# A change to a kernel

A Trainium2 kernel in raw Bass. Each change is traced through the code before it is run; then its result is given, and at the end why.

## The inputs

From the reference program:

~~~python
D_MODEL = 1024
BATCH = 1
SEQ = 512
DEPTH = 2
N_MIXERS = 2
N_A = (DEPTH + 1) // 2
N_B = DEPTH // 2
A_HEADS = 16
A_KV_HEADS = 4
A_GROUP = A_HEADS // A_KV_HEADS
A_HEAD_DIM = 64
A_QKV = A_HEADS * A_HEAD_DIM + 2 * A_KV_HEADS * A_HEAD_DIM
WINDOW = 128
BLK = 128
B_HEADS = 16
Q_LORA = 384
KV_LORA = 256
NOPE_DIM = 64
ROPE_DIM = 32
V_DIM = 64
B_IN = Q_LORA + KV_LORA + ROPE_DIM
ROPE_THETA = 10000.0
D_FF = int(math.ceil(8 * D_MODEL / 3 / 256) * 256)
EPS = 1e-6
NEG = -1e30
kernel_name = "hybrid_swa_sink_alibi_mla_swiglu_encoder"
_drawn_inputs = setup_inputs
def setup_inputs(seed: int = 0) -> dict:
    key = jax.random.key(seed)
    ks = jax.random.split(key, 20)
    def w(k, shape, fan_in):
        return jax.random.normal(k, shape, jnp.float32) * (fan_in ** -0.5)
    def gain(k, shape):
        return 1.0 + 0.02 * jax.random.normal(k, shape, jnp.float32)
    x = jax.random.normal(ks[0], (BATCH, SEQ, D_MODEL), jnp.float32)
    offset = jax.random.randint(ks[1], (BATCH, 1), 0, 1024, dtype=jnp.int32)
    positions = offset + jnp.arange(SEQ, dtype=jnp.int32)[None, :]
    return {
        "x": x,
        "positions": positions,
        "norm_mix": gain(ks[2], (DEPTH, D_MODEL)),
        "norm_ffn": gain(ks[3], (DEPTH, D_MODEL)),
        "a_w_qkv": w(ks[4], (N_A, D_MODEL, A_QKV), D_MODEL),
        "a_sink": 0.5 * jax.random.normal(ks[5], (N_A, A_HEADS), jnp.float32),
        "a_w_o": w(ks[6], (N_A, A_HEADS * A_HEAD_DIM, D_MODEL), A_HEADS * A_HEAD_DIM),
        "b_w_in": w(ks[7], (N_B, D_MODEL, B_IN), D_MODEL),
        "b_g_q": gain(ks[8], (N_B, Q_LORA)),
        "b_g_kv": gain(ks[9], (N_B, KV_LORA)),
        "b_w_uq": w(ks[10], (N_B, Q_LORA, B_HEADS * (NOPE_DIM + ROPE_DIM)), Q_LORA),
        "b_w_ukv": w(ks[11], (N_B, KV_LORA, B_HEADS * (NOPE_DIM + V_DIM)), KV_LORA),
        "b_w_o": w(ks[12], (N_B, B_HEADS * V_DIM, D_MODEL), B_HEADS * V_DIM),
        "ffn_w_gu": w(ks[13], (DEPTH, D_MODEL, 2 * D_FF), D_MODEL),
        "ffn_w_down": w(ks[14], (DEPTH, D_FF, D_MODEL), D_FF),
        "final_norm": gain(ks[15], (D_MODEL,)),
    }
def setup_inputs(seed=0):
    import zlib
    import numpy as np
    out = dict(_drawn_inputs(seed))
    spreads = {}
    factors = {'norm_mix': 5.948,
     'norm_ffn': 2.866,
     'a_sink': 5.193,
     'b_g_q': 8.0,
     'b_g_kv': 8.0,
     'final_norm': 2.86}
    for name, (base, spread) in spreads.items():
        noise = np.random.default_rng([zlib.crc32(name.encode()), seed]).standard_normal(out[name].shape)
        drawn = base * np.exp(spread * noise) if base else spread * noise
        out[name] = __import__('jax').numpy.asarray(drawn.astype(out[name].dtype))
    for name, factor in factors.items():
        out[name] = (out[name] * factor).astype(out[name].dtype)
    return out
~~~

## The kernel

This version passes the check below. Parts that the changes do not touch are left out, as marked.

~~~python
from contextlib import ExitStack
import numpy as np
import concourse.bass as bass
from concourse import mybir
F32 = mybir.dt.float32
F32R = mybir.dt.float32r
I32 = mybir.dt.int32
ALU = mybir.AluOpType
ACT = mybir.ActivationFunctionType
AX_X = mybir.AxisListType.X
P = 128
D = 1024
KD = D // P
T = 512
NT = T // P
# ... lines 16 to 81 left out
        m, e = np.frexp(rest)
        part = float(np.ldexp(np.floor(m * 2048.0), int(e) - 11))
        parts.append(part)
        rest -= part
    return parts
def build(nc, x, positions, norm_mix, norm_ffn, a_w_qkv, a_sink, a_w_o, b_w_in, b_g_q, b_g_kv,
          b_w_uq, b_w_ukv, b_w_o, ffn_w_gu, ffn_w_down, final_norm, out):
    ctx = ExitStack()
    with ctx:
        place = {"at": (nc.sbuf_base + 63) // 64 * 64}
        top = nc.sbuf_usable_end
        def tile_at(name, shape, dtype, offset):
            size = 4 * int(np.prod(shape[1:]))
            assert offset + size <= top, (name, offset + size, top)
            return nc.alloc_sbuf_tensor_at(name, shape, dtype, offset=offset), offset + (size + 31) // 32 * 32
        def tile(name, shape, dtype=F32):
            t, place["at"] = tile_at(name, shape, dtype, place["at"])
            return t
        def region(start, specs):
            tiles, at = [], start
            for name, shape, dtype in specs:
                t, at = tile_at(name, shape, dtype, at)
                tiles.append(t)
            return tiles
        h = tile("h", [P, KD, T])
        x_hi = tile("x_hi", [P, KD, T], F32R)
        x_lo = tile("x_lo", [P, KD, T], F32R)
        ot_start = place["at"]
        ot_hi = tile("ot_hi", [P, KD, T], F32R)
        ot_lo = tile("ot_lo", [P, KD, T], F32R)
        scratch_size = 90 * 1024 + 512
        scratch = place["at"]
        place["at"] += scratch_size
        w_raw = [tile(f"w_raw{s}", [P, SLOT]) for s in range(2)]
        w_hi = [tile(f"w_hi{s}", [P, SLOT], F32R) for s in range(2)]
        w_lo = [tile(f"w_lo{s}", [P, SLOT], F32R) for s in range(2)]
        ident = tile("ident", [P, P])
        ones = tile("ones", [P, 2])
        rs_t = tile("rs_t", [P, T])
        rs_n = tile("rs_n", [P, 8])
        ms_n = tile("ms_n", [P, 3, 8])
        gains = tile("gains", [P, 4, KD, 1])
        g_q = tile("g_q", [P, QL // P])
        g_kv = tile("g_kv", [P, KVL // P])
        minus_sink = tile("minus_sink", [P, HEADS])
        q_gain = tile("q_gain", [P, HEADS // 2])
        sink_in = tile("sink_in", [P, HEADS])
        stat = tile("stat", [P, 3, 8])
        sums_n = tile("sums_n", [P, 8])
        lat_stat = tile("lat_stat", [P, 4, 8])
        q_scale = tile("q_scale", [P, NT])
        cos_n = tile("cos_n", [P, NT, ROPE])
# ... lines 134 to 139 stand in the diff
            region(scratch, [
                ("q_tmp", [P, 2, T], F32), ("aq_hi", [P, 2, 2, T], F32R), ("aq_lo", [P, 2, 2, T], F32R),
                ("ks_hi", [P, 2, T], F32R), ("ks_lo", [P, 2, T], F32R),
                ("kx_hi", [P, 2, T], F32R), ("kx_lo", [P, 2, T], F32R),
                ("s_a", [P, 2, HG, SA], F32),
                ("apt_hi", [P, 2, 3, T], F32R), ("apt_lo", [P, 2, 3, T], F32R),
                ("av", [P, NT, GROUPS, 2 * HD], F32R), ("oa_tmp", [P, 2 * P], F32), ("oa_sum", [P, 2 * P], F32),
                ("spare_hi", [P, W_COLS], F32R), ("spare_lo", [P, W_COLS], F32R)])
        near = [tile_at(f"near{qb}", [P, 3 * P], F32, scratch + scratch_size + qb * 4 * SLOT + 4 * W_COLS)[0]
                for qb in range(NT)]
        (k_f,) = region(scratch + 36 * 1024, [("k_f", [P, 2, T], F32)])
        q_raw0, q_raw1, q_hi0, q_hi1, q_lo0, q_lo1 = region(scratch + 49184, [
            ("q_raw0", [P, W_COLS], F32), ("q_raw1", [P, W_COLS], F32),
            ("q_hi0", [P, W_COLS], F32R), ("q_hi1", [P, W_COLS], F32R),
            ("q_lo0", [P, W_COLS], F32R), ("q_lo1", [P, W_COLS], F32R)])
        q01_raw, q01_hi, q01_lo = (q_raw0, q_raw1), (q_hi0, q_hi1), (q_lo0, q_lo1)
        pos_k, pos_q, dist_i = region(ot_start + 16 * 1024, [
            ("pos_k", [P, T], I32), ("pos_q", [P, NT], I32), ("dist_i", [P, NT, 3 * P], I32)])
        pos_r, pos_f, inv_f, ang, turns, turns_hi, half_sin = region(scratch + 44 * 1024, [
            ("pos_r", [P, NT], I32), ("pos_f", [P, NT], F32), ("inv_f", [P, 16], F32), ("ang", [P, NT, 16], F32),
            ("turns", [P, NT, 16], F32), ("turns_hi", [P, NT, 16], F32), ("half_sin", [P, NT, 16], F32)])
        f_hi, f_lo, gate_t, gate_s, hid = region(ot_start, [
            ("f_hi", [P, HALF, T], F32R), ("f_lo", [P, HALF, T], F32R),
            ("gate_t", [P, T], F32), ("gate_s", [P, T], F32), ("hid", [P, T], F32)])
        sq1, ss1, h_fin, g_fin = region(scratch + 48 * 1024, [
            ("sq1", [P, 2, T], F32), ("ss1", [P, T], F32),
            ("h_fin", [P, 2, T], F32), ("g_fin", [P, KD, P], F32)])
        (out_n,) = region(x_start, [("out_n", [P, NT, D], F32)])
        bq_hi, bq_lo, bk_hi, bk_lo = region(x_start, [
            ("bq_hi", [P, HG, T], F32R), ("bq_lo", [P, HG, T], F32R),
            ("bk_hi", [P, HG, T], F32R), ("bk_lo", [P, HG, T], F32R)])
        cq_hi, cq_lo, ckv_hi, ckv_lo, q_n, bv, o_tmp, o_sum, s_b, bpt_hi, bpt_lo, rope_a = region(scratch, [
            ("cq_hi", [P, QL // P, T], F32R), ("cq_lo", [P, QL // P, T], F32R),
            ("ckv_hi", [P, KVL // P, T], F32R), ("ckv_lo", [P, KVL // P, T], F32R),
            ("q_n", [P, NT, HG * QK], F32),
            ("bv", [P, NT, HG, 2 * HD], F32R), ("o_tmp", [P, T], F32), ("o_sum", [P, T], F32),
            ("s_b", [P, 2, HG, T], F32),
            ("bpt_hi", [P, 2, NT, T], F32R), ("bpt_lo", [P, 2, NT, T], F32R),
            ("rope_a", [P, T], F32)])
        krope_t = ss1
        rope_b = rs_t
        lat, lat_sq = region(scratch + 54 * 1024, [("lat", [P, NT, B_IN], F32), ("lat_sq", [P, QL], F32)])
        banks = [ctx.enter_context(nc.psum_tensor(f"bank{i}", [P, T], F32)) for i in range(8)]
        lat_banks = [banks[b] for b in (0, 1, 2, 3, 4, 5, 2, 5)]
        first_q_banks = [banks[b] for b in (0, 6, 7, 1)]
        def sem(name):
# ... lines 186 to 191 stand in the diff
        oa_read = sem("oa_read")
        oa_rounded = sem("oa_rounded")
        q01_in = [sem("q0_in"), sem("q1_in")]
        q01_hi_ready = sem("q01_hi_ready")
        q01_ready = sem("q01_ready")
        q01_used = sem("q01_used")
        k_f_ready = sem("k_f_ready")
        k_hi_half = sem("k_hi_half")
        k_lo_half = sem("k_lo_half")
        ks_ready = sem("ks_ready")
        kx_in = sem("kx_in")
        v_done = sem("v_done")
        a_read = sem("a_read")
        q_tmp_ready = sem("q_tmp_ready")
        gfin_in = sem("gfin_in")
        w_in = [sem(f"w_in{i}") for i in range(2)]
        w_hi_ready = sem("w_hi_ready")
        w_ready = sem("w_ready")
        w_used = sem("w_used")
        pool_consts = sem("pool_consts")
        vec_consts = sem("vec_consts")
        q_gain_ready = sem("q_gain_ready")
        near_p = sem("near_p")
        near_v = sem("near_v")
        tab_v = sem("tab_v")
        tab_a = sem("tab_a")
        proj_done = sem("proj_done")
        proj_free = sem("proj_free")
        q_out_ready = sem("q_out_ready")
        pt_done = sem("pt_done")
        pt_hi_ready = sem("pt_hi_ready")
        pt_free = sem("pt_free")
        s_done = sem("s_done")
        o_done = sem("o_done")
        o_hi_ready = sem("o_hi_ready")
        o_free = sem("o_free")
        o_read = sem("o_read")
        o_rounded = sem("o_rounded")
        x_sq_ready = sem("x_sq_ready")
        h_act = sem("h_act")
        h_dve = sem("h_dve")
        x_hi_ready = sem("x_hi_ready")
        x_ready = sem("x_ready")
        sq_ready = sem("sq_ready")
        ss_ready = sem("ss_ready")
        st_done = sem("st_done")
        ms_ready = sem("ms_ready")
        rms_n = sem("rms_n")
        rs_step = sem("rs_step")
        rs_n_ready = sem("rs_n_ready")
        rs_spread = sem("rs_spread")
        q_hi_ready = sem("q_hi_ready")
# ... lines 244 to 280 left out
            return ap.bitcast(F32)
        third_block = {C_WOA: (spare_hi[:], spare_lo[:]),
                       C_WOB: tuple(t[:].rearrange("p k t -> p (k t)")[:, 0:W_COLS] for t in (cq_hi, cq_lo))}
        def raw_part(s, cols, kv):
            w = w_raw[s][:, 0:cols]
            return w if not kv else w.rearrange("p (b c d) -> p b c d", c=2, d=HD)
        def split_part(w, s, cols, kv):
            w = w[s][:, 0:cols]
            return w if not kv else w.rearrange("p (c b d) -> p b c d", c=2, d=HD)
        class Norm:
            def __init__(self, number, gain, block_sem, block_base, tiles, sums, o_index):
                self.number, self.gain, self.base = number, gain, KD * number
                self.block_sem, self.block_base = block_sem, block_base
                self.sq, self.ss = tiles
                self.sums, self.o_index = sums, o_index
        K_ORDER = [6, 7, 4, 5, 0, 1, 2, 3]
        LAST = KD - 1
        T_HALVES = (slice(0, T // 2), slice(T // 2, T))
        OUT_HALVES = (slice(0, D // 2), slice(D // 2, D))
        LAST_BANKS, LAST_TURNS = (7, 6), (4, 2)
        late_sums = (banks[0][:, 0:4], banks[1][:, 0:4])
        K_HALVES = ((slice(W_COLS // 2, W_COLS), slice(0, W_COLS // 2)),
                    (slice(0, W_COLS // 2), slice(W_COLS // 2, W_COLS)))
        K_ROUNDS = ((slice(W_COLS // 2, W_COLS * 3 // 4), slice(W_COLS * 3 // 4, W_COLS), slice(0, W_COLS // 2)),
                    K_HALVES[1])
        X_ORDER = [2, 0, 1, 3, 4, 5, 6, 7]
        later = (sq1, ss1)
        U_DOWN0 = U_FFN0 + C_HALF + 2 * HALF
        U_DOWN1 = U_FFN1 + C_HALF + 2 * HALF
        norms = [
            Norm(0, 0, None, None, (None, None), sums_n[:], O_NORM0),
            Norm(1, 2, proj_free, U_WOA, later, banks[4][:, 0:8], O_NORM1),
            Norm(2, 1, proj_free, U_DOWN0, later, banks[0][:, 0:8], None),
            Norm(3, 3, proj_free, U_WOB, later, banks[4][:, 0:8], O_NORM3),
            Norm(4, None, proj_free, U_DOWN1, later, banks[5][:, 0:8], None)]
        qkv_v = a_w_qkv[0].rearrange("(k p) (j n) -> p k j n", p=P, n=P)
        v_v = a_w_qkv[0].rearrange("(k p) n -> p k n", p=P)
        wo_v = [w[0].rearrange("(k p) (m n) -> p k m n", p=P, n=P) for w in (a_w_o, b_w_o)]
        gu_v = [ffn_w_gu[i].rearrange("(k p) (j n) -> p k j n", p=P, n=P) for i in range(2)]
        down_v = [ffn_w_down[i].rearrange("(k p) (m n) -> p k m n", p=P, n=P) for i in range(2)]
        in_v = b_w_in[0].rearrange("(k p) n -> p k n", p=P)
        uq_v = b_w_uq[0].rearrange("(k p) (g n) -> p k g n", p=P, n=HG * QK)
        ukv_v = b_w_ukv[0].rearrange("(k p) (g n) -> p k g n", p=P, n=HG * 2 * HD)
        block = ctx.enter_context(nc.Block())
        @block.sync
        def _(sp):
            def load(c2, s, src, cols):
                if not (isinstance(c2, int) and c2 == 0):
                    wait(sp, w_ready, 2 * c2 + s - 1)
                dst = w_raw[s][:, 0:src.shape[1] * cols].rearrange("p (k n) -> p k n", n=cols)
                sp.dma_start(dst, src).then_inc(w_in[s], 16)
# ... lines 332 to 341 stand in the diff
                sp.dma_start(q01_raw[i][:].rearrange("p (k n) -> p k n", n=P), qkv_v[:, :, i, :]).then_inc(q01_in[i], 16)
            sp.dma_start(pos_k[:], positions[0].partition_broadcast(P)).then_inc(near_in, 16)
            with nc.allow_non_contiguous_dma(reason="positions by partition"):
                sp.dma_start(pos_q[:], positions[0].rearrange("(t p) -> p t", p=P)).then_inc(near_in, 16)
            sp.dma_start(sink_in[:], a_sink[0].partition_broadcast(P)).then_inc(near_in, 16)
            for s in range(2):
                load(C_V // 2, s, v_v[:, 4 * s:4 * s + 4, (HEADS + GROUPS) * HD:], GROUPS * HD)
            for i, g in enumerate((norm_mix[1], norm_ffn[0], norm_ffn[1])):
                load_gain(i + 1, g, small_in)
            with nc.allow_non_contiguous_dma(reason="gains by partition"):
                sp.dma_start(g_q[:], b_g_q[0].rearrange("(k p) -> p k", p=P)).then_inc(small_in, 16)
                sp.dma_start(g_kv[:], b_g_kv[0].rearrange("(k p) -> p k", p=P)).then_inc(small_in, 16)
            sp.wait_ge(ks_ready, 2)
            for src, dst in ((ks_hi, kx_hi), (ks_lo, kx_lo)):
                for half in range(2):
                    there, here = slice((1 - half) * HD, (2 - half) * HD), slice(half * HD, (half + 1) * HD)
                    sp.dma_start(f(dst[there, :, :]), f(src[here, :, :])).then_inc(kx_in, 16)
            for g in range(1, GROUPS):
                for s in range(2):
                    load(C_Q // 2 + g - 1, s, qkv_v[:, :, 2 * g + s, :], P)
            def load_wo(layer, c0):
                with sp.Fori(0, KD // 2) as i:
                    for s in range(2):
                        load(c0 // 2 + i, s, wo_v[layer][:, :, 2 * i + s, :], P)
            def load_ffn(layer, c0):
                for half in range(2):
                    c2 = c0 // 2 + half * C_HALF // 2
                    with sp.Fori(0, HALF) as j:
                        load(c2 + j, 0, gu_v[layer][:, :, half * HALF + j, :], P)
                        load(c2 + j, 1, gu_v[layer][:, :, FB + half * HALF + j, :], P)
                    with sp.Fori(0, KD // 2) as i:
                        for s in range(2):
                            load(c2 + HALF + i, s,
                                 down_v[layer][:, half * HALF:(half + 1) * HALF, 2 * i + s, :], P)
            load_wo(0, C_WOA)
            sp.wait_ge(w_used, C_WOA + 1)
            with nc.allow_non_contiguous_dma(reason="positions by partition"):
                sp.dma_start(pos_r[:], positions[0].rearrange("(t p) -> p t", p=P)).then_inc(pos_in, 16)
            load_ffn(0, C_FFN0)
            for i in range(4):
                load(C_LAT // 2 + i // 2, i % 2, in_v[:, 2 * i:2 * i + 2, :], B_IN)
            with sp.Fori(0, GROUPS) as g:
                load(C_B // 2 + g, 0, uq_v[:, :, g, :], HG * QK)
                load(C_B // 2 + g, 1, ukv_v[:, :, g, :], HG * 2 * HD)
            load_wo(1, C_WOB)
            sp.wait_ge(w_used, C_WOB + 1)
            sp.dma_start(g_fin[:], final_norm.rearrange("(k n) -> k n", n=P).partition_broadcast(P)) \
                .then_inc(gfin_in, 16)
            load_ffn(1, C_FFN1)
            ov = out[0].rearrange("(t p) d -> p t d", p=P)
            for t in range(2):
                sp.wait_ge(out_ready[t], 1)
                sp.dma_start(ov[:, t, :], out_n[:, t, :]).then_inc(out_sent, 16)
            for piece, cols in enumerate(OUT_HALVES):
                for t in (2, 3):
                    sp.wait_ge(out_ready[t % 2], 2 + piece)
                    sp.dma_start(ov[:, t, cols], out_n[:, t, cols]).then_inc(out_sent, 16)
            sp.wait_ge(out_sent, 16 * (2 + 4))
        @block.gpsimd
        def _(pool):
# ... lines 402 to 417 left out
            pool.memset(ident[:], 0.0).then_inc(pool_consts, 1)
            pool.wait_ge(pool_consts, 1)
            pool.affine_select(out=ident[:], in_=ident[:], compare_op=ALU.not_equal, fill=1.0, base=0,
# ... lines 421 to 655 left out
                    normalise(hd + 1, 3)
                    b_w_hi(g + 1, 1)
                    b_w_rest(g + 1, 1)
                    hd = HG * g + 2
                    normalise(hd + 1, 0)
                    b_w_hi(g + 2, 0)
                    normalise(hd + 1, 1)
                    normalise(hd + 1, 2)
                    normalise(hd + 1, 3)
                    b_w_rest(g + 2, 0)
                    o_split((hd - 1) // 2)
                    hd = HG * g + 3
                    normalise(hd + 1, 0)
                    normalise(hd + 1, 1)
                    normalise(hd + 1, 2)
                    normalise(hd + 1, 3)
                else:
                    hd = HG * g + 1
                    b_w_hi(g + 1, 1)
                    normalise(hd + 1, 0)
                    normalise(hd + 1, 1)
                    normalise(hd + 1, 2)
                    normalise(hd + 1, 3)
                    b_w_rest(g + 1, 1)
                    hd = HG * g + 2
                    normalise(hd + 1, 0)
                    normalise(hd + 1, 1)
                    normalise(hd + 1, 2)
                    normalise(hd + 1, 3)
                    o_split((hd - 1) // 2)
                    hd = HG * g + 3
                    pass
            pass
            third_hi(C_WOB)
            hi, lo = third_block[C_WOB]
            pool.wait_ge(w_hi_ready, C_WOB + 3)
            pool.wait_ge(w_ready, C_WOB + 2)
            pool.tensor_tensor(lo, w_raw[0][:, 0:W_COLS], f(hi), ALU.subtract).then_inc(w_ready, 1)
            wo_phase(norms[3], C_WOB)
            ffn_half(1, 0, None, W_COLS)
            ffn_half(1, 1, norms[4], 0)
        @block.scalar
        def _(act):
            def split_x(n, m, b, src=None):
                src = h[:, m, :] if src is None else src
                wait(act, n.block_sem, n.block_base + m + 1)
                if n.gain is not None:
                    act.activation(x_hi[:, m, :], src, ACT.Copy, scale=gains[:, n.gain, m, :]) \
                        .then_inc(x_hi_ready, 1)
                if n.number or not isinstance(m, int):
                    wait(act, ss_ready, n.base + m - 1)
                act.activation(n.sq[:, b, :], src, ACT.Square).then_inc(sq_ready, 1)
            def rms(n):
                act.wait_ge(ms_ready, n.number + 1)
                act.activation(ms_n[:, 1, :], ms_n[:, 0, :], ACT.Sqrt).then_inc(rms_n, 1)
            act.wait_ge(ss_ready, KD)
            def x_square(t):
                act.wait_ge(x_in[t], 16)
                act.activation(x_sq[:, t, :], x_n[:, t, :], ACT.Square, accum_out=sums_n[:, 2 * t:2 * t + 1]) \
                    .then_inc(x_sq_ready, 1)
            def x_high(pos):
                k = K_ORDER[pos]
                if pos < 2:
                    act.wait_ge(h_dve, pos + 1)
                    src = h[:, k, :]
                else:
                    act.wait_ge(pt_done, pos + 1)
                    src = banks[k][:]
                act.activation(x_hi[:, k, :], src, ACT.Copy, scale=gains[:, 0, k, :]).then_inc(x_hi_ready, 1)
            def take_h(m):
                act.wait_ge(x_ready, X_ORDER.index(K_ORDER.index(m)) + 1)
                act.activation(h[:, m, :], banks[m][:], ACT.Copy).then_inc(h_act, 1)
            def q01_high(i):
                act.wait_ge(q01_in[i], 16)
                act.activation(q01_hi[i][:], q01_raw[i][:], ACT.Copy).then_inc(q01_hi_ready, 1)
# ... lines 731 to 737 stand in the diff
            q01_high(0)
            take_h(5)
            take_h(4)
            take_h(3)
            q01_high(1)
            rms(norms[0])
            take_h(0)
            take_h(1)
            take_h(2)
            act.wait_ge(x_sq_ready, NT)
            act.nop().then_inc(sq_ready, KD)
            act.wait_ge(vec_consts, 1)
            act.activation(lat_stat[:, 0, 0:1], ones[:, 0:1], ACT.Exp)
            for m in range(2):
                act.wait_ge(k_f_ready, m + 1)
                act.activation(ks_hi[:, m, :], k_f[:, m, :], ACT.Copy).then_inc(kp_hi_ready, GROUPS)
            def a_q_hi(m):
                act.wait_ge(q_tmp_ready, m + 1)
                if m >= 4:
                    act.wait_ge(s_done, 16 * (m // 2 - 1))
                act.activation(aq_hi[:, m // 2 % 2, m % 2, :], q_tmp[:, m % 2, :], ACT.Copy).then_inc(q_hi_ready, 1)
            def a_v_hi(t):
                if t < NT - 1:
                    act.wait_ge(v_done, t + 1)
                else:
                    act.wait_ge(w_used, C_V + 2)
                bank = banks[6 - t % 2][:, t // 2 * GROUPS * HD:(t // 2 + 1) * GROUPS * HD]
                act.activation(av[:, t, :, 0:HD], bank.rearrange("p (g d) -> p g d", g=GROUPS), ACT.Copy,
                               scale=rs_n[:, 2 * t:2 * t + 1]).then_inc(v_hi_ready, 1)
            def a_exp(b, hd):
                u = 4 * b + hd
                if hd == 0:
                    act.wait_ge(sinkcol_ready, b + 1)
                act.wait_ge(a_read, u + 1)
                view = s_a[:, b % 2, hd, 0:1 + a_keys(b)[1] * P]
                act.activation(view, view, ACT.Exp, scale=-1.0, bias=stat[:, 0, u % 8:u % 8 + 1],
                               accum_out=stat[:, 1, u % 8:u % 8 + 1]).then_inc(exp_ready, 1)
            def a_pt_hi(b, i):
                unit = a_unit(b, i)
                act.wait_ge(pt_done, unit + 1)
                if i == 0 and b >= 2:
                    act.wait_ge(o_done, b - 1)
                act.activation(apt_hi[:, b % 2, i, :], banks[3 + unit % 2][:], ACT.Copy).then_inc(pt_hi_ready, 1)
            def a_w_hi(c2, s):
                act.wait_ge(w_in[s], 16 * c2 + 16)
                act.wait_ge(w_used, 2 * c2 + s - 1)
                act.wait_ge(w_hi_ready, 2 * c2 + s)
                act.activation(w_hi[s][:, 0:W_COLS], w_raw[s][:, 0:W_COLS], ACT.Copy).then_inc(w_hi_ready, 1)
            def a_o_shift(b):
                act.wait_ge(o_done, b + 1)
                if b:
# ... lines 789 to 902 left out
            def cq_high(half):
                for b in range(QL // P):
                    u = half * 3 + b
                    b_pt_hi(T_BPRE + u, lat_banks[u][:, 0:T // 2], cq_hi[:, b, half * T // 2:(half + 1) * T // 2],
# ... lines 907 to 1121 left out
        def _(pe):
# ... lines 1123 to 1137 left out
                    wh, wl = w_block(s, P, k)
                    last = product(banks[6 + unit % 2][:], wh, wl, src_hi[:, k, :], src_lo[:, k, :],
                                   k == 0, k == blocks - 1)
                last.then_inc(w_used, 1)
            def wo_part(c0, u0, s, ks, mark=False):
                if ks[0] == 0:
                    pe.wait_ge(w_ready, c0 + s + 1)
                    pe.wait_ge(proj_free, u0 + s - 1)
                if ks[-1] < KD - 1:
                    pe.wait_ge(o_free, O_B + ks[-1] + 1)
                for k in ks:
                    wh, wl = w_block(s, P, k)
                    last = product(banks[6 + s][:], wh, wl, ot_hi[:, k, :], ot_lo[:, k, :], k == 0, k == KD - 1,
                                   mark and k == ks[0])
                if ks[-1] == KD - 1:
                    last.then_inc(w_used, 1)
            def sum_partitions(n):
                pe.wait_ge(ss_ready, n.base + KD)
                for t in range(NT):
                    last = pe.matmul(n.sums[:, 2 * t:2 * t + 2], n.ss[:, t * P:(t + 1) * P], ones[:],
                                     start=True, stop=True)
                last.then_inc(st_done, 1)
            def spread(n):
                pe.wait_ge(rs_n_ready, n.number + 1)
                if n.o_index:
                    pe.wait_ge(o_free, n.o_index)
                for t in range(NT):
                    last = pe.transpose(banks[5][:, t * P:(t + 1) * P],
                                        rs_n[:, 2 * t:2 * t + 1].to_broadcast([P, P]), ident[:])
                last.then_inc(rs_spread, 1)
            pe.wait_ge(pool_consts, 2)
            def k_pair(pos, w_low, x_low):
                k = K_ORDER[pos]
                if w_low:
                    if pos < KD // 2:
                        pe.wait_ge(*((k_lo_half, 1) if pos < 2 else (w_ready, 1)))
                    else:
                        pe.wait_ge(*((k_lo_half, 2) if pos < 6 else (w_ready, 2)))
                elif x_low:
                    pe.wait_ge(x_ready, X_ORDER.index(pos) + 1)
                else:
                    pe.wait_ge(x_hi_ready, X_ORDER.index(pos) + 1)
                    pe.wait_ge(k_hi_half, (1, 2, 3, 3, 4, 4, 5, 5)[pos])
                w = (w_lo if w_low else w_hi)[pos // 4]
                x = (x_lo if x_low else x_hi)[:, k, :]
                for s in range(2):
                    if pos == 0 and not (w_low or x_low):
                        pe.wait_ge(h_dve, s + 1)
                    at = k % 4 * GROUPS * HD + s * P
                    last = pe.matmul(banks[6 + s][:], w[:, at:at + P], x, start=pos == 0 and not (w_low or x_low),
                                     stop=pos == KD - 1 and w_low)
                    if pos == KD - 1 and w_low:
# ... lines 1190 to 1195 stand in the diff
                        last.then_inc(pt_done, 1)
            pe.wait_ge(h_dve, 1)
            for i in range(6):
                pe.matmul(banks[6][:, 0:P], ident[:], ident[:], start=True, stop=True)
            k_pair(0, False, False)
            k_pair(1, False, False)
            k_pair(0, False, True)
            k_pair(2, False, False)
            k_pair(1, False, True)
            k_pair(3, False, False)
            k_pair(2, False, True)
            k_pair(3, False, True)
            for pos in range(KD // 2):
                k_pair(pos, True, False)
            for pos in range(KD // 2, KD):
                k_pair(pos, False, False)
                k_pair(pos, False, True)
            for pos in range(KD // 2, KD):
                k_pair(pos, True, False)
            pe.wait_ge(h_act, 1)
            spread(norms[0])
            pe.wait_ge(vec_consts, 1)
            pe.wait_ge(h_act, 3)
            for i in range(2):
                pe.wait_ge(q01_ready, i + 1)
                for k in range(KD):
                    at = slice(k * P, (k + 1) * P)
                    last = product(banks[3 + i][:], q01_hi[i][:, at], q01_lo[i][:, at], x_hi[:, k, :], x_lo[:, k, :],
                                   k == 0, k == KD - 1)
                last.then_inc(q01_used, 1)
            def a_v(t):
                if t == 0:
                    pe.wait_ge(proj_free, 1)
                if t == 1:
                    pe.wait_ge(o_free, O_NORM0 + 1)
                if t >= 2:
                    pe.wait_ge(v_ready, t - 1)
                cols = GROUPS * HD
                for k in range(KD):
                    if t == 0 and k % 4 == 0:
                        pe.wait_ge(w_ready, C_V + k // 4 + 1)
                    wh, wl = w_block(k // 4, cols, k % 4)
                    at = slice(t * P, (t + 1) * P)
                    last = product(banks[6 - t % 2][:, t // 2 * cols:(t // 2 + 1) * cols], x_hi[:, k, at], x_lo[:, k, at],
                                   wh, wl, k == 0, k == KD - 1)
                if t < NT - 1:
                    last.then_inc(v_done, 1)
                else:
                    last.then_inc(w_used, 2)
            def a_scores(b, i):
                g, n = divmod(b, NT)
                k0, nk = a_keys(b)
                if b == 0:
# ... lines 1249 to 1267 left out
            def a_turn(b, i):
# ... lines 1269 to 1273 left out
                for j, hd in enumerate((0, 2, 1, 3)):
                    if i == 0 and j != 2:
                        pe.wait_ge(p_ready, 4 * b + hd + 1)
                    last = pe.transpose(banks[3 + unit % 2][:, j * P:(j + 1) * P],
                                        s_a[:, b % 2, hd, 1 + i * P:1 + (i + 1) * P], ident[:])
# ... lines 1279 to 1404 left out
            def ffn_half(layer, half, n, fin=None):
# ... lines 1406 to 1438 left out
                def turn(m0, s):
                    pe.wait_ge(proj_free, U_DOWN1 + m0 + s + 1)
                    pe.wait_ge(pt_free, T_FIN + m0 + s - 1)
                    for t in range(NT):
                        last = pe.transpose(banks[3 + s][:, t * P:(t + 1) * P], h_fin[:, s, t * P:(t + 1) * P], ident[:])
# ... lines 1444 to 1457 left out
            def last_pair(c2, down, turn):
                def block_half(half, ks):
                    for k in ks:
                        wh, wl = w_block(1, P, k)
                        last = product(banks[LAST_BANKS[half]][:, 0:T // 2], wh, wl, f_hi[:, k, T_HALVES[half]],
# ... lines 1463 to 1469 left out
                def late(half):
# ... lines 1471 to 1473 left out
                    for i in range(2):
                        t = 2 * half + i
                        last = pe.transpose(banks[LAST_TURNS[half]][:, i * P:(i + 1) * P],
                                            h_fin[:, 1, t * P:(t + 1) * P], ident[:])
# ... lines 1478 to 1502 left out
            def lat_turn(bank, b, ts):
                for i, t in enumerate(ts):
                    last = pe.transpose(bank[:, i * P:(i + 1) * P], lat[:, t, b * P:(b + 1) * P], ident[:])
# ... lines 1506 to 1571 left out
            def b_turn_q(g, hd, mark=False):
# ... lines 1573 to 1576 left out
                for t in range(NT):
                    last = pe.transpose(banks[3 + u % 2][0:QK, t * P:(t + 1) * P],
                                        q_n[:, t, hd * QK:(hd + 1) * QK], ident[:])
# ... lines 1580 to 1595 left out
            for t in range(NT):
                last = pe.transpose(banks[0][0:ROPE, t * P:(t + 1) * P], lat[:, t, QL + KVL:B_IN], ident[:])
# ... lines 1598 to 1615 left out
            def transposes(hd, i, mark=False):
                u = T_B + B_T[hd][i]
                pe.wait_ge(pt_free, u - 1)
                for qb in range(NT):
                    if i == 0:
                        pe.wait_ge(p_ready, 16 * GROUPS + HG * hd + qb + 1)
                    last = pe.transpose(banks[3 + u % 2][:, qb * P:(qb + 1) * P],
                                        s_b[:, hd % 2, qb, i * P:(i + 1) * P], ident[:])
# ... lines 1624 to 1802 left out
        def _(dve):
# ... lines 1804 to 1815 left out
                    raw = w_raw[s][:, 0:cols].rearrange("p (b c d) -> p b c d", c=2, d=HD)[:, :, part, :]
                    hi, lo = (w[s][:, at].rearrange("p (b d) -> p b d", d=HD) for w in (w_hi, w_lo))
                else:
                    raw, hi, lo = w_raw[s][:, at], w_hi[s][:, at], w_lo[s][:, at]
                ins = dve.tensor_tensor(lo, raw, f(hi), ALU.subtract)
                if part:
                    ins.then_inc(w_ready, 1)
            def split_x_lo(n, m):
                wait(dve, x_hi_ready, n.base + m + 1)
                dve.scalar_tensor_tensor(x_lo[:, m, :], h[:, m, :], gains[:, n.gain, m, :], f(x_hi[:, m, :]),
                                         ALU.mult, ALU.subtract).then_inc(x_ready, 1)
            steps = [0]
            def rs_stepped(ins):
                steps[0] += 1
                ins.then_inc(rs_step, 1)
                dve.wait_ge(rs_step, steps[0])
            def mean_square(n):
                if n.number:
                    dve.wait_ge(st_done, n.number)
                else:
                    dve.wait_ge(x_sq_ready, NT)
                dve.tensor_scalar(ms_n[:, 0, :], n.sums, 1.0 / D, EPS, ALU.mult, ALU.add).then_inc(ms_ready, 1)
            def invert_n(n):
                if n.number:
                    mean_square(n)
                dve.wait_ge(rms_n, n.number + 1)
                rs_stepped(dve.reciprocal(rs_n[:], ms_n[:, 1, :]))
                rs_stepped(dve.tensor_tensor(ms_n[:, 2, :], ms_n[:, 0, :], rs_n[:], ALU.mult))
                rs_stepped(dve.scalar_tensor_tensor(ms_n[:, 2, :], ms_n[:, 2, :], -0.5, rs_n[:], ALU.mult, ALU.mult))
                dve.scalar_tensor_tensor(rs_n[:], ms_n[:, 2, :], 1.5, rs_n[:], ALU.add, ALU.mult) \
                    .then_inc(rs_n_ready, 1)
            def take_rs_t(n):
                dve.wait_ge(rs_spread, {0: 1, 1: 2, 3: 3}[n.number])
                dve.tensor_copy(rs_t[:], banks[5][:]).then_inc(o_free, 1)
                dve.wait_ge(o_free, n.o_index + 1)
            dve.memset(ones[:], 1.0).then_inc(vec_consts, 1)
            for i in range(HEADS):
                dve.memset(q_gain[i % 2 * HD:(i % 2 + 1) * HD, i // 2:i // 2 + 1], HD ** -0.5 / SLOPES[i]) \
                    .then_inc(q_gain_ready, 1)
            def x_low(pos):
                m = K_ORDER[pos]
                dve.wait_ge(x_hi_ready, X_ORDER.index(pos) + 1)
                if pos < 2:
                    dve.wait_ge(h_dve, pos + 1)
                src = h[:, m, :] if pos < 2 else banks[m][:]
                dve.scalar_tensor_tensor(x_lo[:, m, :], src, gains[:, 0, m, :], f(x_hi[:, m, :]),
                                         ALU.mult, ALU.subtract).then_inc(x_ready, 1)
            def k_low(s, part):
                dve.wait_ge(k_hi_half, 2 + 2 * s + part)
                half = K_HALVES[s][part]
                dve.tensor_tensor(w_lo[s][:, half], w_raw[s][:, half], f(w_hi[s][:, half]), ALU.subtract) \
                    .then_inc(w_ready if part else k_lo_half, 1)
# ... lines 1868 to 1877 stand in the diff
            k_low(0, 1)
            for pos in X_ORDER[4:]:
                x_low(pos)
            mean_square(norms[0])
            k_low(1, 0)
            k_low(1, 1)
            dve.nop().then_inc(pt_free, KD)
            q01_low(0)
            invert_n(norms[0])
            q01_low(1)
            take_rs_t(norms[0])
            for m in range(2):
                dve.wait_ge(w_used, m + 1)
                dve.tensor_tensor(k_f[:, m, :], banks[6 + m][:], rs_t[:], ALU.mult).then_inc(k_f_ready, 1)
            dve.nop().then_inc(proj_free, 2)
            def near_distance(qb):
                nk = A_KB[qb][1]
                dve.wait_ge(near_p, qb + 1)
                view = near[qb][:, 0:nk * P]
                dve.tensor_copy(view, dist_i[:, qb, 0:nk * P]).then_inc(near_v, 1)
                dve.wait_ge(near_v, 2 * qb + 1)
                dve.scalar_tensor_tensor(view, view, -1.0, view, ALU.mult, ALU.min).then_inc(near_v, 1)
            near_distance(0)
            for m in range(2):
                dve.wait_ge(k_f_ready, m + 1)
                dve.wait_ge(kp_hi_ready, GROUPS * (m + 1))
                dve.tensor_tensor(ks_lo[:, m, :], k_f[:, m, :], f(ks_hi[:, m, :]), ALU.subtract).then_inc(ks_ready, 1)
            near_distance(1)
            dve.wait_ge(near_in, 3 * 16)
            dve.tensor_scalar(minus_sink[:], sink_in[:], -1.0, None, ALU.mult).then_inc(vec_consts, 1)
            for s in range(2):
                w_split_lo(C_V // 2, s, 4 * GROUPS * HD)
            def a_q_out(m):
                if m < 2:
                    dve.wait_ge(q01_used, m + 1)
                else:
                    dve.wait_ge(w_used, C_Q + m - 1)
                    dve.wait_ge(q_ready, m - 1)
                dve.scalar_tensor_tensor(q_tmp[:, m % 2, :], banks[3 + m if m < 2 else 6][:], q_gain[:, m:m + 1], rs_t[:],
                                         ALU.mult, ALU.mult).then_inc(q_tmp_ready, 1)
            def a_q_lo(m):
                dve.wait_ge(q_hi_ready, m + 1)
                g = m // 2 % 2
                dve.tensor_tensor(aq_lo[:, g, m % 2, :], q_tmp[:, m % 2, :], f(aq_hi[:, g, m % 2, :]), ALU.subtract) \
                    .then_inc(q_ready, 1)
            def a_v_lo(t):
                dve.wait_ge(v_hi_ready, t + 1)
                bank = banks[6 - t % 2][:, t // 2 * GROUPS * HD:(t // 2 + 1) * GROUPS * HD]
                dve.scalar_tensor_tensor(av[:, t, :, HD:2 * HD], bank.rearrange("p (g d) -> p g d", g=GROUPS),
                                         rs_n[:, 2 * t:2 * t + 1], f(av[:, t, :, 0:HD]), ALU.mult, ALU.subtract) \
                    .then_inc(v_ready, 1)
# ... lines 1929 to 2131 left out
            def last_pair(c2, turned):
                def turned_half(half):
                    dve.wait_ge(pt_done, T_FIN + KD + half)
                    dve.tensor_tensor(out_n_v[:, 2 * half:2 * half + 2, LAST, :],
                                      banks[LAST_TURNS[half]][:, 0:T // 2].rearrange("p (t n) -> p t n", t=2),
                                      g_fin[:, LAST, :].unsqueeze(1).to_broadcast([P, 2, P]), ALU.mult) \
                        .then_inc(pt_free, 1)
                def add_half(half):
                    dve.wait_ge(w_used, 2 * c2 + 2 * HALF + KD + half)
                    dve.tensor_tensor(h_fin[:, 1, T_HALVES[half]], h[:, LAST, T_HALVES[half]],
                                      banks[LAST_BANKS[half]][:, 0:T // 2], ALU.add).then_inc(proj_free, 1)
# ... lines 2143 to 2233 left out
            def cq_low(half):
                for b in range(QL // P):
                    u = half * 3 + b
                    cols = slice(half * T // 2, (half + 1) * T // 2)
                    b_pt_lo(T_BPRE + u, lat_banks[u][:, 0:T // 2], cq_lo[:, b, cols], cq_hi[:, b, cols], g_q[:, b:b + 1])
# ... lines 2239 to 2499 left out
_INS = ["x", "positions", "norm_mix", "norm_ffn", "a_w_qkv", "a_sink", "a_w_o", "b_w_in", "b_g_q", "b_g_kv",
        "b_w_uq", "b_w_ukv", "b_w_o", "ffn_w_gu", "ffn_w_down", "final_norm"]
def kernel(**inputs):
# ... lines 2503 to 2510 left out
    args.append(nc.dram_tensor("out_0", (1, T, D), F32, kind="ExternalOutput").ap())
# ... lines 2512 to 2514 left out
~~~

## The check

Each version is built for the chip and then run in the instruction-level simulator with its race detector on. The run must end, and the outputs must be finite and agree with the reference within bounds. A version can fail by a data race, a semaphore race, a deadlock, NaN or inf, wrong values, a read of memory that it has not written, or a refusal by the build. The simulator fills memory that was never written with NaN and refuses most reads of bytes that still belong to an earlier tile.

## Change 1, to the kernel above

~~~diff
--- before.py
+++ after.py
@@ -134,6 +134,7 @@
         sin_n = tile("sin_n", [P, NT, ROPE])
         x_start = ot_start - 2 * 4 * KD * T
         (x_n,) = region(ot_start, [("x_n", [P, NT, D], F32)])
+        (gain_rows,) = region(scratch, [("gain_rows", [KD, P], F32)])
         (x_sq,) = region(scratch + 4 * 1024, [("x_sq", [P, NT, D], F32)])
         (q_tmp, aq_hi, aq_lo, ks_hi, ks_lo, kx_hi, kx_lo, s_a, apt_hi, apt_lo, av, oa_tmp, oa_sum,
          spare_hi, spare_lo) = \
@@ -186,6 +187,8 @@
             return ctx.enter_context(nc.semaphore(name))
         x_in = [sem(f"x_in{i}") for i in range(NT)]
         gain_in = sem("gain_in")
+        gain_turned = sem("gain_turned")
+        gain_ready = sem("gain_ready")
         small_in = sem("small_in")
         pos_in = sem("pos_in")
         near_in = sem("near_in")
@@ -332,10 +335,11 @@
             xv = x[0].rearrange("(t p) d -> p t d", p=P)
             for t in range(NT):
                 sp.dma_start(x_n[:, t, :], xv[:, t, :]).then_inc(x_in[t], 16)
+                if t == 0:
+                    sp.dma_start(gain_rows[:], norm_mix[0].rearrange("(k p) -> k p", p=P)).then_inc(gain_in, 16)
             def load_gain(i, g, landed):
                 with nc.allow_non_contiguous_dma(reason="gains by partition"):
                     sp.dma_start(gains[:, i, :, 0], g.rearrange("(k p) -> p k", p=P)).then_inc(landed, 16)
-            load_gain(0, norm_mix[0], gain_in)
             for s in range(2):
                 load(0, s, v_v[:, 4 - 4 * s:8 - 4 * s, HEADS * HD:(HEADS + GROUPS) * HD], GROUPS * HD)
             for i in range(2):
@@ -731,7 +735,7 @@
             x_square(0)
             x_square(1)
             x_square(2)
-            act.wait_ge(gain_in, 16)
+            act.wait_ge(gain_ready, 1)
             for pos in X_ORDER:
                 x_high(pos)
             x_square(3)
@@ -1190,6 +1194,12 @@
                         last.then_inc(w_used, 1)
             for t in range(NT):
                 pe.wait_ge(x_in[t], 16)
+                if t == 1:
+                    pe.wait_ge(gain_in, 16)
+                    pe.transpose(banks[K_ORDER[-1]][:, T - P:T - P + KD], gain_rows[:], ident[0:KD, 0:KD]) \
+                        .then_inc(gain_turned, 1)
+                if t == NT - 1:
+                    pe.wait_ge(gain_ready, 1)
                 for m in K_ORDER:
                     last = pe.transpose(banks[m][:, t * P:(t + 1) * P], x_n[:, t, m * P:(m + 1) * P], ident[:])
                     if t == NT - 1:
@@ -1868,10 +1878,12 @@
             def q01_low(i):
                 dve.wait_ge(q01_hi_ready, i + 1)
                 dve.tensor_tensor(q01_lo[i][:], q01_raw[i][:], f(q01_hi[i][:]), ALU.subtract).then_inc(q01_ready, 1)
+            dve.wait_ge(gain_turned, 1)
+            dve.tensor_copy(gains[:, 0, :, 0], banks[K_ORDER[-1]][:, T - P:T - P + KD]).then_inc(gain_ready, 1)
             for pos in range(2):
                 dve.wait_ge(pt_done, pos + 1)
                 dve.tensor_copy(h[:, K_ORDER[pos], :], banks[K_ORDER[pos]][:]).then_inc(h_dve, 1)
-            dve.wait_ge(gain_in, 16)
+            dve.wait_ge(gain_ready, 1)
             for pos in X_ORDER[:4]:
                 x_low(pos)
             k_low(0, 0)
~~~

### Trace

1. The diff, hunk by hunk.
 - A new SBUF view `gain_rows` [8, 128] F32 is placed at `scratch`, 512 bytes per partition on partitions 0-7.
 - Two semaphores are added, `gain_turned` and `gain_ready`.
 - SP loads `norm_mix[0]` as 8 rows after `x_in[0]`'s DMA, still incrementing `gain_in` by 16. The strided `load_gain(0, ...)` is dropped.
 - ACT waits `gain_ready` ≥ 1 in place of `gain_in` ≥ 16.
 - PE at t == 1 transposes `gain_rows` into `banks[K_ORDER[-1]][:, 384:392]`; at t == 3 it waits `gain_ready`.
 - DVE waits `gain_turned`, copies those 8 columns to `gains[:, 0, :, 0]` and increments `gain_ready`. Its old `gain_in` wait becomes a `gain_ready` wait.

2. Does `gain_rows` overlap something live? It covers scratch+0 to +512. `x_sq` begins at scratch+4096 and takes 4·1024·4 = 16384 bytes, to +20480. `q_raw0` begins at +49184 and `k_f` at +36864. `q_tmp` is [2, 512] F32 from +0, so it does share the bytes. Its printed writer is `a_q_out` on DVE, behind `q01_used`, and DVE passed `wait_ge(gain_turned, 1)` earlier in its stream, so PE had finished reading. `cq_hi` belongs to the second layer. No collision appears in printed lines.

3. Are the operands legal? The transpose takes in_ [8, 128], identity `ident[0:8, 0:8]`, out [128, 8] F32 in PSUM. The contraction is over 8 partitions starting at partition 0, the output is 128 partitions by 8 columns, and everything is F32. `ident` is complete because PE executes `pe.wait_ge(pool_consts, 2)` earlier. The DMA destination [8, 128] matches the source `"(k p) -> k p"`, whose rows are 512 contiguous bytes. The result out[p, k] = norm_mix[0][k·128 + p] is what the old `"(k p) -> p k"` load gave. The copy's output `gains[:, 0, :, 0]` is [128, 8], matching its input.

4. Who waits for the gains? ACT's `x_high` uses `gains[:, 0, k, :]` after `gain_ready` ≥ 1. DVE's `x_low` uses them after its own wait for `gain_ready` ≥ 1, which matters since the Trainium skill's VectorE page says the DRAIN does not make a same-engine read-after-write safe for a per-partition scalar operand. The wait closes that. Slots 1 to 3 of `gains` are filled by `small_in` DMAs at other bytes.

5. Can the waits form a cycle? SP issues x tile 0, gain rows, then x tiles 1 to 3 with no wait. PE at t == 1 needs `x_in[1]` ≥ 16 and `gain_in` ≥ 16, both from those DMAs. PE raises `gain_turned` to 1; DVE copies; `gain_ready` becomes 1; PE at t == 3 proceeds. DVE's new wait precedes `pt_done` waits, and PE does not need DVE's `h_dve` before finishing the transposes. ACT's three squares need `x_in` and the earlier `ss_ready` wait, and neither new semaphore. No cycle. Each new semaphore has one increment, and `gain_in` one of 16, so no wait can be met by a different increment.

6. What is overwritten in bank 3? `K_ORDER` is [6, 7, 4, 5, 0, 1, 2, 3], so `K_ORDER[-1]` is 3. Data columns per trip are t=0: 0-127, t=1: 128-255, t=2: 256-383, t=3: 384-511. The gain columns 384-391 are rewritten only at t=3, after `pe.wait_ge(gain_ready, 1)`. By byte address the read is ordered. A transpose sets no running sum, so cleared written-bits elsewhere in the bank lose nothing.

7. Is the read ordered by bank too? After the gain transpose, PE goes straight on with t = 1: banks 6, 7, 4, 5, 0, 1, 2, then
 `pe.transpose(banks[3][:, 128:256], x_n[:, 1, 384:512], ident[:])`.
 The trip t = 2 adds `banks[3][:, 256:384]`. Between the gain transpose and these two writes the only PE wait is `x_in[2]`, a DMA semaphore. DVE meanwhile does `tensor_copy(gains[:, 0, :, 0], banks[3][:, 384:392])` on all 128 partitions, released by `gain_turned`. The wait on `gain_ready` comes only at `t == NT - 1`. So the VectorE read and two TensorE writes, same bank and same four quadrants, have no edge between them.

8. Do disjoint columns excuse it? The Trainium skill's PSUM page says two engines on the same bank and quadrant at once raise `PSUM_COLLISION`, disjoint columns included, and that the guard must be by bank × quadrant, not by address. DVE may still be busy with its memsets: one for `ones` and sixteen for `q_gain` precede the copy, so its start is not tied to PE's progress. Seven transposes stand between `gain_turned` and the first bank 3 write at t = 1, which gives some time but no order.

9. Does the surrounding code keep banks apart this way? `x_low(pos)` reads bank m only after `x_hi_ready`, so after ACT's read of that bank; `take_h` waits `x_ready`, after DVE's. `k_pair` waits `h_dve` before writing banks 6 and 7. `LAST_BANKS` and `LAST_TURNS` give the two halves separate banks although they would fit in one. The new read lacks a comparable edge until t = 3.

10. The remaining neighbours: x transposes into bank 3 at t = 0 precede the gain transpose on PE's queue, and the skill states that matmuls complete in program order, so `gain_turned` covers them. DVE's later reads of bank 3 in `x_low` stand behind `x_hi_ready`, which follows `pt_done`. Nothing else changes.

11. Weighing: values, deadlock, space and unwritten reads all close. The one open place is the DVE read of bank 3 against PE's t = 1 and t = 2 writes into bank 3, unordered because the wait guards only the column overlap at t = 3. If the detector judges bank access by ordering, it reports this; if only by bytes or by actual overlap in time, the seven transposes may hide it. The forecast is a PSUM bank conflict.

Verdict before the run: it fails with a data race (chance of passing: 27 in 100).

### Result

The version failed with a data race.

~~~text
PsumBankConflict: PSUM bank conflict (core 0): DVE READ(bank3) and the earlier PE WRITE(bank3) both use PSUM bank 3, partitions 0-31, and nothing orders them: the earlier instruction is PE instruction #17 and engine DVE is only synchronized with PE instructions through #9.
Prior Instruction I-2876 :  PE Matmult out=[dt.float32@bank3_set+128:[[512, 128], [1, 128]]] in=[dt.float32@ident_60_set:[[128, 128], [1, 128]], dt.float32@x_n_77_set+1408:[[4096, 128], [1, 128]]] start_tensor_calc=True stop_tensor_calc=True is_transpose=True tile_size=(128, 128) tile_position=(0, 0) 
Current Instruction I-7501 : DVE TensorCopy wait:S[gain_turned]>=1 out=[dt.float32@gains_65_set:[[32, 128], [1, 8]]] in=[dt.float32@bank3_set+384:[[512, 128], [1, 8]]]  update:S[gain_ready]++1
~~~

## Trying a fix

Step 7 found it. PE #17 is the eighth transpose at `t == 1` (`x_n` +1408 into bank 3 +128); `gain_turned` covers PE only through #9. The `gain_ready` wait must precede #17, and only bank 3's write needs it, so it belongs inside the `m` loop.

~~~diff
--- before.py
+++ after.py
@@ -1199,7 +1199,7 @@
                     pe.transpose(banks[K_ORDER[-1]][:, T - P:T - P + KD], gain_rows[:], ident[0:KD, 0:KD]) \
                         .then_inc(gain_turned, 1)
-                if t == NT - 1:
-                    pe.wait_ge(gain_ready, 1)
                 for m in K_ORDER:
+                    if t == 1 and m == K_ORDER[-1]:
+                        pe.wait_ge(gain_ready, 1)
                     last = pe.transpose(banks[m][:, t * P:(t + 1) * P], x_n[:, t, m * P:(m + 1) * P], ident[:])
                     if t == NT - 1:
~~~

The DVE copy now ends before PE's next write to bank 3 at `t == 1`, and queue order puts the writes of `t == 2` and `t == 3` behind the same wait. The copy waits only for `gain_turned`, which PE raises earlier, and the printed DVE lines before it hold no wait on PE, so no cycle appears. The remaining risk is a second fault hidden behind this one, such as a later reuse of `gain_rows` in a left-out line. Chance of passing: 90 in 100.

The patched version passed the check.

The pass confirms that moving the `gain_ready` wait ends the conflict and that no further fault the check sees stood behind it; the patched version was not run on a chip. The patch cures the fault. It gives up the overlap of DVE's copy with PE's transposes into the other banks at `t == 2`. The gain transpose could instead stand after bank 3's write at `t == 2`, with the wait kept before the next one; that order was not run.

## Why change 1 failed

The deciding rule is the Trainium skill's PSUM page: guard by bank × quadrant, not by address. Before the change the gains went by DMA straight to SBUF, and DVE's reads of the x banks stood behind `pt_done` or `x_hi_ready`, after PE's last transpose into each.

A run on a chip would go wrong if the accesses overlapped in time: that page measured `PSUM_COLLISION` and wrong reads for such pairs, disjoint columns included. No run here shows whether they would overlap.

The trace in hindsight. The forecast was right, and step 7 decided it, with step 8's point that distance on PE's queue is no order. The doubt left in step 11, whether the checker judges "only by bytes or by actual overlap in time", is settled: the message reports disjoint columns because "nothing orders them".

The failing run left step 2's space view and step 5's cycle search untested beyond its first failure. The patched version ran to the end and passed, which agrees with both.

To carry over. When a small result borrows spare columns of a PSUM bank that another engine is still filling, check that a wait orders the read, one way or the other, against every write that the other engine makes anywhere in that bank and quadrant, not just against the write to the same columns.
